# A change to a kernel

A Trainium2 kernel in raw Bass. Each change is traced through the code before it is run; then its result is given, and at the end why.

## The inputs

From the reference program:

~~~python
D_MODEL = 1024
BATCH = 1
SEQ = 512
DEPTH = 2
DEC_BATCH = 8
DEC_SEQ = 8
PAST_LEN = 2048
PAGE_SIZE = 128
N_A_LAYERS = DEPTH // 2
N_B_LAYERS = DEPTH - N_A_LAYERS
A_EXPAND = 128
A_HEADS = D_MODEL // A_EXPAND
A_DK = A_EXPAND
A_DV = D_MODEL // A_HEADS
A_CHUNK = 64
B_HEADS = 16
B_HEAD_DIM = D_MODEL // B_HEADS
Q_BLOCK = 128
D_FF = ((8 * D_MODEL // 3 + 255) // 256) * 256
RMS_EPS = 1e-6
MASK_VALUE = -1e30
MIN_F = 1e-30
kernel_name = 'hgrn2_fox_yoco_step'
F32 = jnp.float32
_drawn_inputs = setup_inputs
def setup_inputs(seed: int = 0) -> dict:
    key = jax.random.key(seed)
    ks = jax.random.split(key, 24)
    n_pages = PAST_LEN // PAGE_SIZE
    n_used = DEC_BATCH * n_pages
    n_pool = (5 * n_used + 3) // 4
    res = (2 * DEPTH) ** -0.5
    sd = D_MODEL ** -0.5
    def nrm(k, shape, s):
        return s * jax.random.normal(k, shape, F32)
    def gain(k, shape):
        return 1.0 + 0.05 * jax.random.normal(k, shape, F32)
    page_table = jax.random.permutation(ks[6], n_pool)[:n_used].reshape(DEC_BATCH, n_pages).astype(jnp.int32)
    return {
        'x_prompt': nrm(ks[0], (BATCH, SEQ, D_MODEL), 1.0),
        'x_sample': nrm(ks[1], (DEC_BATCH, DEC_SEQ, D_MODEL), 1.0),
        'state_hgrn': nrm(ks[2], (N_A_LAYERS, DEC_BATCH, A_HEADS, A_DK, A_DV), 0.5),
        'cache_k': nrm(ks[3], (n_pool, PAGE_SIZE, B_HEADS, B_HEAD_DIM), 1.0),
        'cache_v': nrm(ks[4], (n_pool, PAGE_SIZE, B_HEADS, B_HEAD_DIM), 1.0),
        'cache_logf': jax.nn.log_sigmoid(3.0 + jax.random.normal(ks[5], (n_pool, PAGE_SIZE, B_HEADS), F32)),
        'page_table': page_table,
        'a_norm': gain(ks[7], (N_A_LAYERS, D_MODEL)),
        'a_w_in': nrm(ks[8], (N_A_LAYERS, D_MODEL, 2 * A_HEADS * A_DK + 2 * A_HEADS * A_DV), sd),
        'a_lb': nrm(ks[9], (N_A_LAYERS, A_HEADS * A_DK), 0.5),
        'a_onorm': gain(ks[10], (N_A_LAYERS, A_DV)),
        'a_w_out': nrm(ks[11], (N_A_LAYERS, A_HEADS * A_DV, D_MODEL), sd * res),
        'kv_norm': gain(ks[12], (D_MODEL,)),
        'w_kvf': nrm(ks[13], (D_MODEL, 2 * B_HEADS * B_HEAD_DIM + B_HEADS), sd),
        'b_f': 3.0 + nrm(ks[14], (B_HEADS,), 0.1),
        'k_norm': gain(ks[15], (B_HEAD_DIM,)),
        'b_norm': gain(ks[16], (N_B_LAYERS, D_MODEL)),
        'b_wq': nrm(ks[17], (N_B_LAYERS, D_MODEL, B_HEADS * B_HEAD_DIM), sd),
        'q_norm': gain(ks[18], (N_B_LAYERS, B_HEAD_DIM)),
        'b_wo': nrm(ks[19], (N_B_LAYERS, B_HEADS * B_HEAD_DIM, D_MODEL), sd * res),
        'ffn_norm': gain(ks[20], (DEPTH, D_MODEL)),
        'w_gate_up': nrm(ks[21], (DEPTH, D_MODEL, 2 * D_FF), sd),
        'w_down': nrm(ks[22], (DEPTH, D_FF, D_MODEL), (D_FF ** -0.5) * res),
    }
def setup_inputs(seed=0):
    import zlib
    import numpy as np
    out = dict(_drawn_inputs(seed))
    spreads = {}
    factors = {'cache_logf': 2.934, 'a_onorm': 3.198, 'b_norm': 8.0, 'q_norm': 8.0}
    for name, (base, spread) in spreads.items():
        noise = np.random.default_rng([zlib.crc32(name.encode()), seed]).standard_normal(out[name].shape)
        drawn = base * np.exp(spread * noise) if base else spread * noise
        out[name] = __import__('jax').numpy.asarray(drawn.astype(out[name].dtype))
    for name, factor in factors.items():
        out[name] = (out[name] * factor).astype(out[name].dtype)
    return out
~~~

## The kernel

This version passes the check below. Parts that the changes do not touch are left out, as marked.

~~~python
from contextlib import ExitStack
import numpy as np
import concourse.bass as bass
from concourse import mybir
F32 = mybir.dt.float32
F32R = mybir.dt.float32r
I32 = mybir.dt.int32
ACT = mybir.ActivationFunctionType
ALU = mybir.AluOpType
AX = mybir.AxisListType
P = 128
D = 1024
KD = D // P
SEQ = 512
NB, NQ = 8, 8
NS = NB * NQ
T = SEQ + NS
HALF = T // 2
H = 8
BH, DH = 16, 64
# ... lines 21 to 24 left out
EPS = 1e-6
MIN_F = 1e-30
MASK = -1e30
LEVELS = 7
BEGUN = 7
SLEVELS = 3
def split_masks(n, levels):
    s, t = np.arange(n)[:, None], np.arange(n)[None, :]
    out = [(s >> (l + 1) == t >> (l + 1)) & ((s >> l) & 1 == 0) & ((t >> l) & 1 == 1) for l in range(levels)]
    out.append(s == t)
    return np.stack(out, axis=1).astype(np.float32)
def shape_constants():
    i = np.arange(P)
    hq = i[:, None]
    row_head = i // 32 * 2 + i // 16 % 2 * 8 + i // NQ % 2
    c = {
        "c_ident": np.eye(P),
        "c_ones": np.ones((2, PAST + NQ)),
        "c_mean": np.full((P, P), 1.0 / P),
        "c_headmean": (i[:, None] // DH == i[None, :] // DH) / DH,
        "c_tri": (i[:, None] <= i[None, :]),
        "c_causal": np.where(i[None, :] <= i[:, None], 0.0, MASK),
        "c_scausal": np.where(np.arange(NQ)[None, :] <= hq % NQ, 0.0, MASK),
        "c_headrow": np.tile(np.arange(BH)[:, None] == row_head[None, :], (2, 1)),
        "c_rowsel": (i[:, None, None] // 8 == row_head[None, None, :]) * (i[:, None, None] % 4 == np.arange(4)[None, :, None]),
        "c_pickq": (i[:, None, None, None] // 16 % 2 == np.arange(2)[None, :, None, None])
# ... lines 51 to 57 stand in the diff
        "c_newtri": ((i[:NS, None] // NQ == i[None, :NS] // NQ) & (i[:NS, None] <= i[None, :NS])),
    }
    c = {k: np.ascontiguousarray(v, dtype=np.float32) for k, v in c.items()}
    c["c_pickq"] = c["c_pickq"].reshape(P, -1)
    return c
class Core:
    def __init__(self, nc, stack):
        self.nc, self.stack, self.open = nc, stack, []
    def sb(self, stack, name, shape, dt=F32):
        return stack.enter_context(self.nc.sbuf_tensor(name, shape, dt))
    def page(self, sp, b, p):
        at = b * PAGES + p
        return sp.value_load(self.table[0:1, at:at + 1], min_val=0, max_val=self.n_pool - 1)
    def weights(self, stack, name):
        tile = lambda n, dt: stack.enter_context(self.nc.sbuf_tensor(name + n, [P, KF, P], dt, side="right"))
        self.ring = tile("wraw", F32), tile("wh", F32R), tile("wl", F32R)
    def both(self, stack, name, shape):
        rounded = self.sb(stack, name, shape, F32R)
        size = shape[1] * shape[2]
        return rounded, self.nc.alloc_sbuf_tensor_at(name + "_plain", [P, size], F32, offset=self.nc.sbuf_base - 4 * size)
    def sem(self, name):
        self.open.append(self.nc.alloc_semaphore(name=name))
        return self.open[-1]
    def retire(self):
        self.nc.clear_and_free_semaphores(self.open)
        self.nc.all_engine_barrier()
# ... lines 84 to 86 left out
class FirstNorm:
    def __init__(self, k, st, gain, room):
# ... lines 89 to 93 left out
        self.rows, self.mean = [late[:, 0], late[:, 1], kept[:, 0], kept[:, 1], new], k.sb(st, "x_mean", [P, 5])
# ... lines 95 to 98 left out
        self.squared, self.logged, self.rooted, self.even, self.odd, self.turned, self.weighed, self.high, self.low, self.rawed, self.raw = (
            k.sem("x_" + n) for n in ("squared", "logged", "rooted", "even", "odd", "turned", "weighed", "high", "low", "rawed", "raw"))
# ... lines 101 to 168 left out
                                  k.ident[0:n, 0:n])
            mm.then_inc(self.turned, 1)
    def bank(self, c):
        return 2 * c if c < 4 else 2
    def banks(self, c):
        n, _ = self.tokens(c)
        return self.k.ps[:, self.bank(c):self.bank(c) + (1 if c == 4 else 2), :].rearrange("p a (f n) -> p (a f) n", n=n)
    def vector(self, dve, first_weights):
        k = self.k
        dve.memset(self.one, 1.0).then_inc(self.set, 1)
        dve.memset(self.warm, 1.0).then_inc(self.set, 1)
        gains = k.ps[:, 6:8, :].rearrange("p a (f n) -> p (a f) n", n=P)
        dve.wait_ge(self.spread, 2)
        for c in range(5):
            n, _ = self.tokens(c)
            dve.wait_ge(self.loaded[c], 16)
            dve.tensor_tensor(self.scaled[0:n, c], self.rows[c][0:n], gains[0:n], ALU.mult).then_inc(self.weighed, 1)
        dve.wait_ge(self.rooted, 2)
        for c in (0, 2, 4):
            n, _ = self.tokens(c)
            dve.wait_ge(self.weighed, c + 1)
            dve.tensor_scalar(self.scaled[0:n, c], self.scaled[0:n, c], self.mean[0:n, c:c + 1], None, ALU.mult).then_inc(self.even, 1)
        first_weights()
        for c in range(5):
            _, cols = self.tokens(c)
# ... lines 194 to 203 stand in the diff
            for c in range(4):
                mm = pe.transpose(k.ps[:, bank, c * P:(c + 1) * P], self.rows[c][:, f, :], k.ident[:])
        else:
            for g in range(KD):
                mm = pe.transpose(k.ps[:, bank, g * NS:(g + 1) * NS], self.rows[4][0:NS, g, :], k.ident[0:NS, 0:NS])
        mm.then_inc(self.rawed, 1)
    def raw_copy(self, act, f):
        k = self.k
        act.wait_ge(self.rawed, f + 1)
        if f < KD:
            ins = act.activation(k.xT[:, f, 0:SEQ], k.ps[:, self.raw_bank(f), :], ACT.Copy)
        else:
            ins = act.activation(k.xT[:, :, SEQ:T], k.ps[:, self.raw_bank(f), :].rearrange("p (f n) -> p f n", f=KD), ACT.Copy)
        ins.then_inc(self.raw, 1)
def hgrn_layer(k, gain, next_weights):
    nc, ps = k.nc, k.ps
    names = ("high", "low", "used", "evicted", "squashed", "floored", "keyed", "ones", "prefix", "suffix", "early", "late", "decayed", "even",
             "turned", "scored", "rowed", "keyrows", "picked", "attended", "placed", "masked", "read", "state", "advanced",
             "output", "squared", "meant", "logged", "rstd", "gain", "gated", "yhigh", "ylow", "consts", "sloaded", "pstored", "stored",
             "lbtop", "lbexp", "lbtotal", "lbdone")
    e = {n: k.sem("hg_" + n) for n in names}
    loaded = [k.sem(f"hg_loaded{s}") for s in range(2)]
    w = k.w["a_w_in"][0].rearrange("(k p) n -> p k n", p=P)
    UNITS = 4
    Q, F, V, G = range(UNITS)
    DIAG = 5
    widths = [T if l < SLEVELS else SEQ for l in range(LEVELS)]
    with ExitStack() as st:
        sb = lambda n, shape, dt=F32: k.sb(st, "hg_" + n, shape, dt)
        wraw, wh, wl = (r[:, 0:2 * KD, :].rearrange("p (s k) n -> p s k n", s=2) for r in k.ring)
        levels = sb("levels", [P, sum(widths)])
        first = FirstNorm(k, st, gain, levels)
        pre, suf = sb("pre", [P, T]), sb("suf", [P, T])
        keys, q, v, gate = sb("keys", [P, 2, T]), sb("q", [P, 2, T]), sb("v", [P, T]), sb("gate", [P, 2, T])
        qd, kd = sb("qd", [P, 2, T]), sb("kd", [P, T])
        last, slast = sb("last", [P, 2, 4]), sb("slast", [P, 2, NB])
        vt, kt = sb("vt", [P, 4, P]), sb("kt", [P, 4, P])
        svt, skt = sb("svt", [NS, P]), sb("skt", [NS, P])
        picked = k.ring[0][:, 2 * KD:KF, :].rearrange("p k n -> p (k n)").rearrange("p (b a n) -> p b a n", b=2, a=2)
        spicked = sb("spicked", [NS, 128])
# ... lines 244 to 256 stand in the diff
        xh, xl = k.fh[:, 0:KD, :], k.fh[:, KD:2 * KD, :]
        def parts(ap, l, width):
            return ap[:, 0:width].rearrange("p (a r b) -> p a r b", r=2, b=1 << l)
        def rows(c, n=1):
            return slice(32 * c, 32 * (c + n))
        with nc.Block() as block:
            @block.sync
            def _(sp):
                def load(n):
                    h, u = divmod(n, UNITS)
                    if n >= 2:
                        sp.wait_ge(e["low"], n - 1)
                    src = w[:, :, (u * H + h) * P:(u * H + h + 1) * P] if h < H else next_weights[:, :, u * P:(u + 1) * P]
                    sp.dma_start(wraw[:, n % 2], src).then_inc(loaded[n % 2], 16)
                def fetch_state(h):
                    if h > 0:
                        sp.wait_ge(e["advanced"], h)
                        sp.wait_ge(e["read"], h)
                    sp.dma_start(s0[:], k.state_hgrn[0, :, h].rearrange("b d v -> d b v")).then_inc(e["sloaded"], 16)
                def store(h):
                    sp.wait_ge(e["state"], 4 * h + 4)
                    sp.dma_start(k.out["hgrn_prompt"][0, 0, h], S[:, 3, :]).then_inc(e["pstored"], 16)
                    sp.wait_ge(e["advanced"], h + 1)
                    sp.dma_start(k.out["hgrn_sample"][0, :, h].rearrange("b d v -> d b v"), snew[:]).then_inc(e["stored"], 16)
                sp.dma_start(k.ident[:], k.w["c_ident"]).then_inc(first.consts, 16)
                first.loads(sp)
                load(0)
                load(1)
                first.late_loads(sp)
                for dst, src in ((pairs, "c_pairs"), (spairs, "c_spairs"), (quarter, "c_quarter"), (batch, "c_batch")):
                    sp.dma_start(dst[:], k.w[src]).then_inc(e["consts"], 16)
                for h in range(H):
                    load(UNITS * h + 2)
                    load(UNITS * h + 3)
                    if h >= 2:
                        store(h - 2)
                    if h >= 1:
# ... lines 294 to 299 stand in the diff
                sp.wait_ge(e["consts"], 64)
                sp.wait_ge(first.late, 16 * len(k.late_loads))
                sp.wait_ge(e["pstored"], 16 * H)
                sp.wait_ge(e["stored"], 16 * H)
            @block.tensor
            def _(pe):
                def unit(h, u):
                    n = UNITS * h + u
                    if n > 0:
                        pe.wait_ge(e["evicted"], n)
                    pe.wait_ge(e["low"], n + 1)
                    if n == 0:
                        pe.wait_ge(first.low, 3)
                    for half in ((0,), (1,)) if n == 0 else ((0, 1),):
                        if half == (1,):
                            pe.wait_ge(first.low, 5)
                        for t in range(KD):
                            for i, (wt, at) in enumerate(((wh, k.xh), (wh, k.xl), (wl, k.xh))):
                                for a in half:
                                    mm = pe.matmul(ps[:, a, 0:HALF], wt[:, n % 2, t, :], at[:, t, a * HALF:(a + 1) * HALF],
                                                   start=t == 0 and i == 0, stop=t == KD - 1 and i == 2)
                    mm.then_inc(e["used"], 1)
                def tile(out, a, b):
                    return pe.matmul(out, a, b, start=True, stop=True, skip_group_check=True)
                def scores(h):
                    kk, qq = keys[:, h % 2], q[:, h % 2]
                    pe.wait_ge(e["decayed"], h + 1)
                    pe.wait_ge(e["evicted"], UNITS * h + V + 1)
                    if h > 0:
# ... lines 329 to 335 stand in the diff
                        pe.transpose(ps[:, turns[h], c * P:(c + 1) * P], v[:, c * P:(c + 1) * P], k.ident[:])
                        pe.transpose(ps[:, turns[h] + 1, c * P:(c + 1) * P], kd[:, c * P:(c + 1) * P], k.ident[:])
# ... lines 338 to 343 stand in the diff
                    for a in range(4):
                        for l in range(DIAG + 1):
                            for c in range(4):
                                cols = slice(a * P + 32 * c, a * P + 32 * (c + 1))
                                left, right = (kk, qq) if l == DIAG else (x[l], x[l])
                                at = a % 2 * 192 + l * 32
                                tile(ps[rows(c), 2 + a // 2, at:at + 32], left[:, cols], right[:, cols])
                        for c in (0, 2):
                            s = a * P + 32 * c
                            tile(ps[rows(c), 4, a * 96:a * 96 + 32], x[5][:, s:s + 32], x[5][:, s + 32:s + 64])
                        for c in (0, 1):
                            s = a * P + 32 * c
                            tile(ps[rows(c), 4, a * 96 + 32:a * 96 + 96], x[6][:, s:s + 32], x[6][:, a * P + 64:(a + 1) * P])
                    for l in range(SLEVELS + 1):
                        for c in range(2):
                            cols = slice(SEQ + 32 * c, SEQ + 32 * (c + 1))
                            left, right = (kk, qq) if l == SLEVELS else (x[l], x[l])
                            mm = tile(ps[rows(c), 2, 384 + l * 32:384 + (l + 1) * 32], left[:, cols], right[:, cols])
                    mm.then_inc(e["scored"], 1)
                def states(h):
                    pe.wait_ge(e["rowed"], h + 1)
                    pe.wait_ge(e["keyrows"], h + 1)
                    pe.wait_ge(e["masked"], h + 1)
# ... lines 367 to 373 stand in the diff
                    pe.wait_ge(e["attended"], h + 1)
                    pe.wait_ge(e["placed"], h + 1)
                    pe.wait_ge(e["state"], 4 * h + 4)
                    pe.wait_ge(e["sloaded"], 16 * h + 16)
                    for c in range(4):
                        pe.matmul(ps[:, 4, c * P:(c + 1) * P], vt[:, c, :], att[:, c, :], start=True, stop=c == 0)
                        if c > 0:
                            pe.matmul(ps[:, 4, c * P:(c + 1) * P], S[:, c - 1, :], qd[:, h % 2, c * P:(c + 1) * P], start=False, stop=True)
                    pe.matmul(ps[:, 5, 0:NS], svt[:], satt[:], start=True, stop=True)
                    for b in range(NB):
                        for r in (slice(0, 64), slice(64, P)):
                            mm = pe.matmul(ps[r, 5, b * NQ:(b + 1) * NQ], s0[:, b, r], qd[:, h % 2, SEQ + b * NQ:SEQ + (b + 1) * NQ],
                                           start=False, stop=True, skip_group_check=True)
                    mm.then_inc(e["read"], 1)
                def means(h):
                    pe.wait_ge(e["squared"], h + 1)
                    pe.wait_ge(e["advanced"], h + 1)
                    if h == H - 1:
                        pe.wait_ge(e["logged"], h)
                    for a in range(2):
                        mm = pe.matmul(ps[:, 6 + a, 0:HALF], k.mean[:], outs[h][1][:, a * HALF:(a + 1) * HALF], start=True, stop=True)
                    mm.then_inc(e["meant"], 1)
                def next_unit(first_head, end):
                    n = UNITS * H
                    for t in range(first_head, end):
                        pe.wait_ge(e["ylow"], t + 1)
# ... lines 400 to 435 left out
            def _(act):
# ... lines 437 to 445 left out
                def forget(h):
# ... lines 447 to 450 left out
                    if h >= 1:
                        act.wait_ge(e["decayed"], h)
# ... lines 453 to 458 left out
                def even_keys(h):
                    act.wait_ge(e["keyed"], h + 1)
                    act.wait_ge(e["scored"], h)
                    act.activation(parts(x[0], 0, T)[:, :, 0, :], parts(keys[:, h % 2], 0, T)[:, :, 0, :], ACT.Copy
                                   ).then_inc(e["even"], 1)
                def token_rows(h):
# ... lines 465 to 467 left out
                    act.activation(vt[:].rearrange("p c n -> p (c n)"), ps[:, turns[h], :], ACT.Copy)
                    act.activation(kt[:].rearrange("p c n -> p (c n)"), ps[:, turns[h] + 1, :], ACT.Copy)
                    act.wait_ge(e["scored"], h + 1)
                    act.activation(svt[:], ps[0:NS, 4, 384:512], ACT.Copy).then_inc(e["rowed"], 1)
                def far_blocks(h):
                    far = ps[:, 4, 0:384].rearrange("p (a n) -> p a n", a=4)
                    act.wait_ge(e["scored"], h + 1)
                    act.wait_ge(e["attended"], h + 1)
                    for c in (0, 2):
                        act.activation(att[rows(c), :, 32 * (c + 1):32 * (c + 2)], far[rows(c), :, 0:32], ACT.Copy)
                    act.activation(att[0:64, :, 64:P], far[0:64, :, 32:96], ACT.Copy).then_inc(e["placed"], 1)
# ... lines 479 to 493 left out
                def head_high(h):
                    act.wait_ge(e["gated"], h + 1)
                    act.activation(xh[:, h, :], outs[h][0][:], ACT.Copy).then_inc(e["yhigh"], 1)
                first.scalar(act)
                act.wait_ge(e["lbtop"], 1)
                act.activation(lb_p[:], lb_d[:], ACT.Exp).then_inc(e["lbexp"], 1)
                for p in range(H):
                    evict(p, Q, q[:, p % 2], ACT.Copy)
                    split(UNITS * p + 2)
                    if p >= 2:
                        head_rstd(p - 2)
                    forget(p)
                    split(UNITS * p + 3)
                    if p >= 2:
                        head_high(p - 2)
                    if p >= 1:
                        token_rows(p - 1)
                    even_keys(p)
                    if p >= 1:
                        far_blocks(p - 1)
                    evict(p, V, v[:], ACT.Copy)
                    split(UNITS * p + 4)
                    evict(p, G, gate[:, p % 2], ACT.Silu)
                    split(UNITS * p + 5)
                    if p >= 1:
                        head_out(p - 1)
# ... lines 520 to 536 stand in the diff
                    pool.wait_ge(e["high"], n + 1)
                    pool.tensor_tensor(wl[:, n % 2], wraw[:, n % 2], wh[:, n % 2].bitcast(F32), ALU.subtract).then_inc(e["low"], 1)
                def ones(h):
                    if h > 0:
                        pool.wait_ge(e["decayed"], h)
# ... lines 542 to 549 stand in the diff
                pool.wait_ge(e["consts"], 64)
                for p in range(H + 1):
                    if p < H:
                        low(UNITS * p + 2)
                        ones(p)
# ... lines 555 to 560 stand in the diff
            @block.vector
            def _(dve):
                STEPS = LEVELS + 1
                def lower_bound():
                    dve.wait_ge(first.late, 16 * len(k.late_loads))
                    dve.tensor_scalar(k.qn8[:], k.qn[:], DH ** -0.5, None, ALU.mult)
                    dve.tensor_tensor(lb_d[:], k.a_lb[:], k.a_lb[:], ALU.subtract).then_inc(e["lbtop"], 1)
                    dve.wait_ge(e["lbexp"], 1)
                    dve.reciprocal(lb_r[:], lb_p[:]).then_inc(e["lbtotal"], 1)
                    dve.wait_ge(e["lbtotal"], 1)
                    dve.tensor_tensor(lb_q[:], lb_p[:], lb_r[:], ALU.mult).then_inc(e["lbtotal"], 1)
                    dve.wait_ge(e["lbtotal"], 2)
                    dve.tensor_tensor(k.lb[:, :, 0], lb_q[:], lb_q[:], ALU.subtract).then_inc(e["lbtotal"], 1)
                    dve.wait_ge(e["lbtotal"], 3)
                    dve.tensor_scalar(k.lb[:, :, 1], k.lb[:, :, 0], -1.0, 1.0, ALU.mult, ALU.add).then_inc(e["lbdone"], 1)
                def floor(h):
                    dve.wait_ge(e["floored"], h + 1)
                    dve.tensor_scalar(pre[:], pre[:], MIN_F, None, ALU.max).then_inc(e["prefix"], 1)
                def total(l, second, width):
                    half = parts(pre[:], l, width)[:, :, 1 if second else 0, (1 << l) - 1:1 << l]
                    return half.broadcast_to([P, width >> (l + 1), 1 << l])
                def widen(h, l):
                    width = T if l < SLEVELS else SEQ
                    first, second = (parts(r[:], l, width)[:, :, i, :] for i, r in ((0, suf), (1, pre)))
                    dve.wait_ge(e["prefix"], STEPS * h + l + 1)
                    if l == 0:
                        dve.wait_ge(e["ones"], h + 1)
                        dve.tensor_copy(first, second).then_inc(e["suffix"], 1)
                    else:
                        dve.wait_ge(e["suffix"], LEVELS * h + l)
                        dve.wait_ge(e["early"], (LEVELS - 1) * h + l)
                        dve.tensor_tensor(first, first, total(l, True, width), ALU.mult).then_inc(e["suffix"], 1)
                    dve.wait_ge(e["late"], LEVELS * h + l + 1)
                    dve.wait_ge(e["suffix"], LEVELS * h + l + 1)
                    dve.tensor_tensor(second, second, total(l, False, width), ALU.mult).then_inc(e["prefix"], 1)
                def weigh(h, l):
                    late, early = (parts(x[l], l, widths[l])[:, :, i, :] for i in (1, 0))
                    if l > 0:
                        dve.wait_ge(e["suffix"], LEVELS * h + l)
                        dve.tensor_tensor(early, parts(keys[:, h % 2], l, widths[l])[:, :, 0, :],
                                          parts(suf[:], l, widths[l])[:, :, 0, :], ALU.mult).then_inc(e["early"], 1)
                    dve.wait_ge(e["prefix"], STEPS * h + l + 1)
                    dve.tensor_tensor(late, parts(q[:, h % 2], l, widths[l])[:, :, 1, :],
                                      parts(pre[:], l, widths[l])[:, :, 1, :], ALU.mult).then_inc(e["late"], 1)
                def decays(h, first, end):
                    if first == 0:
                        dve.wait_ge(e["scored"], h)
# ... lines 608 to 611 left out
                def carried(h):
                    dve.wait_ge(e["suffix"], LEVELS * (h + 1))
                    dve.tensor_tensor(kd[:], keys[:, h % 2], suf[:], ALU.mult)
# ... lines 615 to 618 left out
                    dve.tensor_tensor(qd[:, h % 2], q[:, h % 2], pre[:], ALU.mult)
                    dve.tensor_copy(last[:, h % 2, :], pre[:, P - 1:SEQ:P])
                    dve.tensor_copy(slast[:, h % 2, :], pre[:, SEQ + NQ - 1:T:NQ]).then_inc(e["decayed"], 1)
                def attend(h):
                    wide = lambda ap, n: ap.unsqueeze(2).broadcast_to([ap.shape[0], ap.shape[1], n])
                    dve.wait_ge(e["scored"], h + 1)
# ... lines 625 to 628 left out
                    dve.tensor_copy(skt[:], ps[0:NS, 3, 384:512]).then_inc(e["keyrows"], 1)
                    for b in range(2):
                        dve.tensor_tensor(picked[:, b], ps[:, 2 + b, 0:384].rearrange("p (a n) -> p a n", a=2),
                                          pairs[:].unsqueeze(1).broadcast_to([P, 2, 192]), ALU.mult).then_inc(e["picked"], 1)
                    dve.tensor_tensor(spicked[:], ps[0:NS, 2, 384:512], spairs[:], ALU.mult).then_inc(e["picked"], 1)
# ... lines 634 to 640 left out
                    for c in range(4):
                        dve.tensor_tensor(att[:, c, :].rearrange("p (a n) -> p a n", a=4),
                                          blocks[:, c, :].unsqueeze(1).broadcast_to([P, 4, 32]), wide(quarter[:], 32), ALU.mult)
                    dve.wait_ge(e["picked"], 5 * h + 5)
                    dve.tensor_tensor(satt[:].rearrange("p (a n) -> p a n", a=2), sblocks[:].unsqueeze(1).broadcast_to([NS, 2, 32]),
                                      wide(quarter[0:NS, 0:2], 32), ALU.mult).then_inc(e["attended"], 1)
                def carry(h):
# ... lines 648 to 650 left out
                    for c in range(4):
# ... lines 652 to 654 left out
                        else:
                            dve.wait_ge(e["state"], 4 * h + c)
                            ins = dve.scalar_tensor_tensor(S[:, c, :], S[:, c - 1, :], last[:, h % 2, c:c + 1], u, ALU.mult, ALU.add)
                        ins.then_inc(e["state"], 1)
                def advance(h):
# ... lines 660 to 662 left out
                    for b in range(NB):
                        ins = dve.scalar_tensor_tensor(snew[:, b, :], s0[:, b, :], slast[:, h % 2, b:b + 1],
                                                       ps[:, turns[h] + b // 4, b % 4 * P:(b % 4 + 1) * P], ALU.mult, ALU.add)
                    ins.then_inc(e["advanced"], 1)
                def head_gate(h):
                    o, rs = outs[h]
                    dve.wait_ge(e["rstd"], h + 1)
                    dve.scalar_tensor_tensor(rs[:], rs[:], k.onorm[:, 0:1], gate[:, h % 2], ALU.mult, ALU.mult).then_inc(e["gain"], 1)
                    dve.wait_ge(e["gain"], h + 1)
                    dve.tensor_tensor(o[:], o[:], rs[:], ALU.mult).then_inc(e["gated"], 1)
# ... lines 673 to 702 left out
class PastDecay:
# ... lines 704 to 709 left out
        self.turned, self.rows, self.arows, self.summed, self.offset, self.negated, self.anegated, self.high, self.low, self.stored = (
            k.sem("pd_" + n) for n in ("turned", "rows", "arows", "summed", "offset", "negated", "anegated", "high", "low", "stored"))
        self.cum, self.new, self.newparted, self.newstored = (k.sem("pd_" + n) for n in ("cum", "new", "newparts", "newstored"))
    def load_pages(self, sp):
        k = self.k
        sp.dma_start(self.pages[:], k.w["page_table"].rearrange("b p -> (b p)").unsqueeze(1)).then_inc(self.pages_loaded, 16)
# ... lines 716 to 719 left out
    def room(self, st, x_at):
# ... lines 721 to 725 left out
        self.off, self.lnew = k.sb(st, "pd_off", [P, PAGES + 1]), k.sb(st, "pd_lnew", [P, NQ])
        self.cum2, self.cnew = k.sb(st, "pd_cum", [P, 2, NQ]), k.sb(st, "pd_cnew", [P, 2, NQ])
        self.newparts = k.sb(st, "pd_newparts", [P, 2, NQ], F32R)
# ... lines 729 to 732 left out
    def load_new(self, sp, logs_stored):
        sp.wait_ge(logs_stored, 32)
        for b in range(NB):
# ... lines 736 to 747 left out
    def load_shift(self, sp):
        sp.wait_ge(self.newstored, 32)
        for c in range(4):
            for a in range(2):
                at = a * DH + c * 2 * NQ
                sp.dma_start(self.shift[32 * c + 16 * a:32 * c + 16 * a + 16, :], self.k.new_decay[:, at:at + 2 * NQ].rearrange("b n -> n b"),
# ... lines 754 to 779 left out
    def spread(self, g):
        return (self.lf.rearrange("t p (b h) -> t h b p", h=BH)[:, 4 * g:4 * g + 4],
                self.bank(g).rearrange("t (h b p) -> t h b p", h=4, b=NB))
    def quarter(self, ap, g):
# ... lines 784 to 788 left out
    def act_high(self, act, g):
# ... lines 790 to 795 left out
        act.activation(self.quarter(self.parts[:, 0], g), self.quarter(self.neg, g), ACT.Copy).then_inc(self.high, 1)
    def pool_low(self, pool, g):
        pool.wait_ge(self.high, g + 1)
        pool.tensor_tensor(self.quarter(self.parts[:, 1], g), self.quarter(self.neg, g), self.quarter(self.parts[:, 0], g).bitcast(F32),
# ... lines 800 to 804 left out
    def dve_negate(self, dve, g):
# ... lines 806 to 812 left out
        if g % 2 == 0:
            dve.scalar_tensor_tensor(self.quarter(self.neg, g).rearrange("p (a n) -> p a n", a=4),
                                     self.bank(g).rearrange("p (a n) -> p a n", a=4), -1.0,
                                     self.off[:, 4 * g:4 * g + 4].unsqueeze(2).broadcast_to([P, 4, P]), ALU.mult, ALU.add).then_inc(self.negated, 1)
# ... lines 817 to 822 left out
    def pool_new(self, pool):
        pool.wait_ge(self.newloaded, 16 * NB)
# ... lines 825 to 827 left out
        while step < NQ:
# ... lines 829 to 831 left out
            pool.tensor_tensor(tile[:, 1 - at, step:NQ], tile[:, at, step:NQ], tile[:, at, 0:NQ - step], ALU.add).then_inc(self.new, 1)
# ... lines 833 to 837 left out
        pool.tensor_scalar(self.cnew[:, 1, :], self.cnew[:, 0, :], -1.0, None, ALU.mult).then_inc(self.cum, 1)
# ... lines 839 to 843 left out
class Pages:
# ... lines 845 to 847 left out
    STEPS = NB * PAGES // 2
    def __init__(self, k):
# ... lines 850 to 854 left out
        while len(self.order) < 2 * NB * PAGES:
# ... lines 856 to 862 left out
        first, pages = (2 * n - lag, 2) if n < self.STEPS else (last - lag + 4 * (n - self.STEPS), 4)
# ... lines 864 to 871 left out
    def load(self, sp, l, number=None):
# ... lines 873 to 880 left out
def attention(k, kf, qf, vrows, oT, past, pages, row_stored, room):
    nc, ps = k.nc, k.ps
    e = {n: k.sem("at_" + n) for n in (
        "const", "fixed", "selected", "filled", "scored", "saved", "mx", "max", "exp", "sum", "inv", "queries", "tailed",
        "vnew", "mixed", "om", "newrows", "selloaded", "headed")}
    u = {n: k.sem("pa_" + n) for n in (
        "const", "rounded", "ones", "qhigh", "khigh", "qlow", "klow", "rows", "scored", "max", "exp", "inv", "scaled", "mixed", "done")}
# ... lines 888 to 894 left out
    TILE, VW = 2 * 2 * NQ, 2 * P
    U = 8
    FIRST_UNIT, PAIR_STEPS, PARTS_AT, OUT_AT, TAIL_AT = 15, 7, 4, 5, 6
    def exp_step(c, half):
        return SEQ_STEPS * (c + 1) + (half if c < NB - 1 else 0)
    def prob_step(c, half):
        return SEQ_STEPS * (c + 1) + (2 if c < NB - 1 else 1) + half
# ... lines 902 to 911 left out
    for n in range(LAST + 1):
# ... lines 913 to 918 left out
        for c in range(NB):
# ... lines 920 to 925 left out
        for c in range(NB):
# ... lines 927 to 942 left out
        first, at[0] = at[0], at[0] + (size + 31) // 32 * 32
# ... lines 944 to 958 left out
    rowl, rown = put("rowl", [2 * BH, P], F32R), put("rown", [2 * BH, NB, NQ], F32R)
    scausal, pickq = put("scausal", [P, NQ]), put("pickq", [P, 2 * C * NQ])
    mx, tot, nm, total, inv = (put(n, [P, w]) for n, w in (("mx", G + 1), ("tot", 3), ("nm", 1), ("total", 1), ("inv", 2)))
    stail, ptail = put("stail", [P, NQ]), put("ptail", [P, NQ])
# ... lines 963 to 968 left out
    vn, ptt, headrow = room[0:NQ, 0:D], room[0:NQ, D:D + P], room[0:2 * BH, D + P:D + 2 * P]
# ... lines 970 to 973 left out
    def packed(b, r):
        t = qp[DH * r:DH * (r + 1), b % 2]
        return bass.AP(t.tensor, t.offset + r * NQ, [list(t.ap[0]), [C * TILE + 2 * NQ, 2], [TILE, C], [1, NQ]])
    def query(b, r):
        return qs[DH * r:DH * (r + 1), :, b * NQ:(b + 1) * NQ].rearrange("p (a j) n -> p a j n", a=2)
# ... lines 979 to 984 left out
    with nc.Block() as block:
        @block.sync
        def _(sp):
# ... lines 988 to 999 left out
            def row(b):
                if b >= 2:
                    sp.wait_ge(e["scored"], SEQ_STEPS * (b - 1))
# ... lines 1003 to 1008 left out
            def unit_rows(j):
                if j == 0:
                    sp.wait_ge(u["ones"], 2)
                else:
                    sp.wait_ge(u["scored"], U * j)
                sp.dma_start(qb[DH + 2:DH + 4].bitcast(F32), k.cum_prompt[0:2, 2 * j:2 * j + 2]).then_inc(u["rows"], 16)
                sp.dma_start(kb[DH:DH + 2].bitcast(F32), k.cum_prompt[2:4, 2 * j:2 * j + 2]).then_inc(u["rows"], 16)
            def next_weights(n):
                if n == 0:
                    sp.wait_ge(e["scored"], KSTEPS)
# ... lines 1019 to 1036 left out
            for n in range(LAST + AHEAD):
                b = (n - AHEAD + 1) // SEQ_STEPS + 1
                if (n - AHEAD + 1) % SEQ_STEPS == 0 and 2 <= b < NB:
# ... lines 1040 to 1043 left out
                for c in range(NB):
# ... lines 1045 to 1052 left out
        def _(pe):
# ... lines 1054 to 1067 left out
            def scores(n):
# ... lines 1069 to 1086 left out
                mm.then_inc(e["scored"], 1)
            def tail(b):
# ... lines 1089 to 1095 left out
                pe.matmul(bank[:, 0:NQ], rowl[:], rown[:, b, :], start=True, stop=False, skip_group_check=True)
                pe.matmul(bank[:, 0:NQ], k.ident[:], scausal[:], start=False, stop=False, skip_group_check=True)
                for a in range(2):
                    for c in range(C):
                        mm = pe.matmul(bank[tile(c), 0:NQ], qp[:, b % 2, C * a + c, :], ks[:, C * a + c, b * NQ:(b + 1) * NQ],
# ... lines 1101 to 1109 left out
            def new_probabilities(c):
                n = ring["new", c]
                reuse(n)
                pe.transpose(ring_bank(n)[0:NQ, 0:P], ptail[:], k.ident[:]).then_inc(e["filled"], 1)
# ... lines 1114 to 1131 left out
            def pick(c):
# ... lines 1133 to 1135 left out
                for a in range(2):
                    mm = pe.matmul(ring_bank(n)[:, a * C * NQ:(a + 1) * C * NQ], om[:, a * P:(a + 1) * P],
                                   pickq[:, a * C * NQ:(a + 1) * C * NQ], start=True, stop=True)
                mm.then_inc(e["filled"], 1)
            def unit_score(w):
# ... lines 1141 to 1156 left out
                pe.matmul(out, qb[:, a, i * P:(i + 1) * P], kb[:, a, 0:n], start=False, stop=True).then_inc(u["scored"], 1)
# ... lines 1158 to 1175 left out
            for n in range(LAST + 1):
# ... lines 1177 to 1183 left out
                for c in range(NB):
# ... lines 1185 to 1190 left out
                for c in range(NB):
# ... lines 1192 to 1205 left out
        def _(act):
            def key(n, f):
                x = ring["key", n, f]
                act.wait_ge(e["filled"], x + 1)
                if n > 0:
                    act.wait_ge(e["scored"], n)
                act.activation(kt[:, f, :], ring_bank(x), ACT.Copy).then_inc(copied["act"], 1)
            def save(group):
                b, g = divmod(group, G)
                act.wait_ge(e["scored"], 2 * group + 2)
# ... lines 1216 to 1235 left out
            def query_high(j):
                if j == 0:
                    act.wait_ge(row_stored, 128)
                else:
                    act.wait_ge(u["scored"], U * j)
# ... lines 1241 to 1263 left out
            for n in range(LAST + 1):
# ... lines 1265 to 1278 left out
                for c in range(NB):
# ... lines 1280 to 1285 left out
                for c in range(NB):
# ... lines 1287 to 1303 left out
        def _(pool):
            raw, high, low = (r[:, 0:2 * KD, :] for r in k.ring)
# ... lines 1306 to 1308 left out
            for j in range(KD):
                if j > 0:
                    pool.wait_ge(u["scored"], U * j)
# ... lines 1312 to 1324 left out
            pool.tensor_tensor(low, raw, high.bitcast(F32), ALU.subtract).then_inc(nextw["low"], 1)
        @block.vector
        def _(dve):
            def key(n, f):
                x = ring["key", n, f]
                dve.wait_ge(e["filled"], x + 1)
                if n > 0:
                    dve.wait_ge(e["scored"], n)
# ... lines 1333 to 1343 left out
            def tail(b):
# ... lines 1345 to 1348 left out
                dve.tensor_scalar(stail[:], ring_bank(n)[:, 0:NQ], past.shift[:, b:b + 1], None, ALU.add).then_inc(e["tailed"], 1)
# ... lines 1350 to 1353 left out
            def queries(b):
                if b >= 2:
                    dve.wait_ge(e["scored"], SEQ_STEPS * (b - 1))
# ... lines 1357 to 1365 left out
            def new_probabilities(c):
# ... lines 1367 to 1370 left out
                dve.tensor_copy(ptt, ring_bank(n)[0:NQ, 0:P]).then_inc(copied["dve"], 1)
# ... lines 1372 to 1378 left out
            def outputs(c):
# ... lines 1380 to 1383 left out
                dve.scalar_tensor_tensor(om[:], ps[:, MIX_BANK, 0:VW], inv[:, c % 2:c % 2 + 1], rowhead[:], ALU.mult, ALU.mult).then_inc(e["om"], 1)
            def finish(c):
                n = ring["pick", c]
                dve.wait_ge(e["filled"], n + 1)
                dve.tensor_copy(oT[:].rearrange("p (j n) -> p j n", j=J)[:, :, c * NQ + SEQ:(c + 1) * NQ + SEQ],
                                ring_bank(n)[:, 0:J * NQ].rearrange("p (j n) -> p j n", j=J)).then_inc(copied["dve"], 1)
            def unit_max(w):
                n, s = width(w), slice(w % U, w % U + 1)
                dve.wait_ge(u["scored"], w + 1)
# ... lines 1393 to 1395 left out
            def unit_scale(w):
# ... lines 1397 to 1402 left out
                dve.tensor_scalar(upr[:, w % 2, 0:n], upr[:, w % 2, 0:n], uinv[:, s], None, ALU.mult).then_inc(u["scaled"], 1)
# ... lines 1404 to 1413 left out
            for n in range(LAST + 1):
                t, turned = unit_pair(n), unit_pair(n - 1)
                for c in range(NB):
# ... lines 1417 to 1427 left out
                for c in range(NB):
# ... lines 1429 to 1434 left out
                for c in range(NB):
# ... lines 1436 to 1447 left out
                if n % SEQ_STEPS == 2 and 2 <= n // SEQ_STEPS + 1 < NB:
# ... lines 1449 to 1460 left out
def trunk(k, name, gains, layer, w_first, split=None, heads=None, ready=0, begun=0, small=None, spilled=False):
    nc, ps, gain = k.nc, k.ps, gains[f"ffn{layer}"]
# ... lines 1463 to 1496 left out
    with ExitStack() as st:
        sb = lambda n, shape, dt=F32: k.sb(st, f"{name}_{n}", shape, dt)
# ... lines 1499 to 1517 left out
        with nc.Block() as block:
# ... lines 1519 to 1692 left out
            def _(dve):
                def weigh(n):
# ... lines 1695 to 1698 left out
                    dve.tensor_tensor(part(wraw, n), part(wraw, n), rows[:].unsqueeze(2).broadcast_to([P, KD, width(n)]), ALU.mult
# ... lines 1700 to 1708 left out
                def low(f):
                    dve.wait_ge(e["xhigh"], f + 1)
                    x, high, rest = k.xT[:, f % KD, :], k.xh[:, f % KD, :].bitcast(F32), k.xl[:, f % KD, :]
                    if f < KD:
                        dve.scalar_tensor_tensor(rest, x, gain[:, f:f + 1], high, ALU.mult, ALU.subtract).then_inc(e["xlow"], 1)
# ... lines 1714 to 1720 left out
                def scale_gate(n):
# ... lines 1722 to 1727 left out
                    dve.tensor_tensor(halves(gate[:, i % 2, :]), out(n), halves(rstd[:]), ALU.mult).then_inc(e["gated"], 1)
# ... lines 1729 to 1731 left out
                    dve.tensor_tensor(gate[:, i % 2, :], gate[:, i % 2, :], rstd[:], ALU.mult).then_inc(e["scaled"], 1)
                def multiply(n):
# ... lines 1734 to 1740 left out
                    dve.tensor_tensor(halves(prod[:]), halves(gate[:, i % 2, :]), out(n), ALU.mult).then_inc(e["product"], 1)
# ... lines 1742 to 1776 left out
class AttentionInputs:
    def __init__(self, k, row_stored, past, pages):
# ... lines 1779 to 1784 left out
        self.raw = fl[:, 10 * D + 2 * T:10 * D + 4 * T].rearrange("p (a n) -> p a n", a=2)
# ... lines 1786 to 1873 left out
        k, e, ps = self.k, self.e, self.k.ps
# ... lines 1875 to 1932 left out
    def scalar(self, act, n):
        k, e, ps, sq, c4 = self.k, self.e, self.k.ps, self.sq, self.c4
# ... lines 1935 to 1954 left out
        if self.head(n):
# ... lines 1956 to 1959 left out
            act.activation(self.raw[:, g % 2, :], self.flat(n), ACT.Square).then_inc(e["squared"], 1)
            act.wait_ge(e["squared"], g + 1)
            act.activation(self.sqh[:, g % 2, :], self.raw[:, g % 2, :], ACT.Copy).then_inc(e["sqhigh"], 1)
# ... lines 1963 to 1981 left out
    def copy_out(self, dve, n, out, rstd, used, count, freed):
# ... lines 1983 to 1985 left out
        if which == "f":
            dve.tensor_tensor(halves(self.z), out, halves(rstd[0:BH, :]), ALU.mult).then_inc(e["fz"], 1)
            dve.wait_ge(e["fz"], 1)
        elif which == "v":
            if j >= 2:
                dve.wait_ge(e["valturned"], j - 1)
            dve.tensor_tensor(halves(self.v[:, j % 2, :]), out, halves(rstd[:]), ALU.mult).then_inc(e["vcopied"], 1)
            dve.wait_ge(e["vcopied"], j + 1)
        else:
            dve.tensor_tensor(halves(self.flat(n)), out, halves(rstd[:]), ALU.mult).then_inc(e["copied"], 1)
            dve.wait_ge(e["copied"], n)
        dve.sem_inc(freed, 1)
    def vector(self, dve, n):
        k, e, ps, c4 = self.k, self.e, self.k.ps, self.c4
# ... lines 2000 to 2019 left out
        if self.head(last) and (last - 1) % self.group == self.group - 1:
            for i in range(last - self.group + 1, last + 1):
                gain = k.qn8 if self.units[i][0] == "q" else k.kn
                dve.wait_ge(e["rstd"], i)
                dve.scalar_tensor_tensor(self.flat(i), self.flat(i), gain[:, 0:1], self.sq[:, (i - 1) % self.group, :], ALU.mult, ALU.mult
                                         ).then_inc(e["scaled"], 1)
        if self.head(n):
# ... lines 2027 to 2030 left out
            dve.tensor_tensor(self.sql[:, g % 2, :], self.raw[:, g % 2, :], self.sqh[:, g % 2, :].bitcast(F32), ALU.subtract
# ... lines 2032 to 2039 left out
OUTS = [("y_prompt", (1, SEQ, D)), ("y_sample", (NB, NQ, D)), ("hgrn_prompt", (1, 1, H, P, P)),
        ("k_prompt", (1, SEQ, BH, DH)), ("v_prompt", (1, SEQ, BH, DH)), ("logf_prompt", (1, SEQ, BH)),
        ("hgrn_sample", (1, NB, H, P, P)), ("k_sample", (NB, NQ, BH, DH)), ("v_sample", (NB, NQ, BH, DH)),
        ("logf_sample", (NB, NQ, BH))]
def program(nc, a, outs):
    with ExitStack() as stack:
# ... lines 2046 to 2048 left out
        sb = lambda name, shape, dt=F32: k.sb(stack, name, shape, dt)
        k.ps = stack.enter_context(nc.psum_tensor("ps", [P, 8, 512], F32))
# ... lines 2051 to 2057 left out
        k.neg_decay = nc.dram_tensor("neg_decay", [NB * BH, 2, PAST], F32).ap()
        k.neg_new = nc.dram_tensor("neg_new", [2, NB * BH, NQ], F32).ap()
        k.x_spill = nc.dram_tensor("x_spill", [P, KD * T], F32).ap()
        k.new_decay = nc.dram_tensor("new_decay", [NB, BH * NQ], F32).ap()
# ... lines 2062 to 2066 left out
        k.table = sb("table", [1, NB * PAGES], I32)
        k.late_loads = [(k.table[:], a["page_table"].rearrange("b p -> (b p)").unsqueeze(0)), (k.mean[:], a["c_mean"]),
# ... lines 2069 to 2110 left out
def kernel(**inputs):
# ... lines 2112 to 2114 left out
    arrays = {n: np.ascontiguousarray(inputs[n]) for n in _INS}
    arrays.update(shape_constants())
    arrays["c_eps"] = np.full((P, 1), EPS, np.float32)
# ... lines 2118 to 2123 left out
~~~

## The check

Each version is built for the chip and then run in the instruction-level simulator with its race detector on. The run must end, and the outputs must be finite and agree with the reference within bounds. A version can fail by a data race, a semaphore race, a deadlock, NaN or inf, wrong values, a read of memory that it has not written, or a refusal by the build. The simulator fills memory that was never written with NaN and refuses most reads of bytes that still belong to an earlier tile.

## Change 1, to the kernel above

~~~diff
--- before.py
+++ after.py
@@ -51,7 +51,7 @@
                    * (i[:, None, None, None] // 32 == np.arange(4)[None, None, :, None])
                    * (i[:, None, None, None] % NQ == np.arange(NQ)[None, None, None, :]),
         "c_rowhead": np.tile(np.repeat(i[:, None] // NQ % 2 == np.arange(2)[None, :], DH, axis=1), (1, 2)),
-        "c_batch": np.arange(NS)[:, None] // NQ == np.arange(NB)[None, :],
+        "c_batch": np.arange(NS)[:, None] // NQ % 4 == np.arange(4)[None, :],
         "c_quarter": hq // 32 == np.arange(4)[None, :],
         "c_pairs": np.tile(split_masks(32, 5).reshape(32, -1), (4, 1)),
         "c_spairs": np.tile(split_masks(32, SLEVELS).reshape(32, -1), (2, 1)),
@@ -194,10 +194,10 @@
             dve.wait_ge(self.high, c + 1)
             dve.tensor_tensor(k.xl[:, :, cols], self.banks(c), k.xh[:, :, cols].bitcast(F32), ALU.subtract).then_inc(self.low, 1)
     def raw_bank(self, f):
-        return f % 2 + (0 if f < 4 else 2)
+        return f if f < 4 else f % 2 + 2
     def raw_turn(self, pe, f):
         k = self.k
-        if f >= 2:
+        if f >= 4:
             pe.wait_ge(self.raw, f - 1)
         bank = self.raw_bank(f)
         if f < KD:
@@ -244,13 +244,13 @@
         blocks, sblocks = sb("blocks", [P, 4, 32]), sb("sblocks", [NS, 32])
         att, satt = sb("att", [P, 4, P]), sb("satt", [NS, NS])
         S, s0 = sb("S", [P, 4, P]), sb("s0", [P, NB, P])
-        vm = sb("vm", [NS, NB, P])
+        vm = sb("vm", [NS, 4, P])
         snew = k.fh_plain[:, 2 * KD * T + 2 * D:2 * KD * T + 3 * D].rearrange("p (b n) -> p b n", b=NB)
         o, rs = sb("o", [P, T]), sb("rs", [P, T])
         outs = [(o, rs)] * (H - 1) + [(pre, suf)]
         turns = [6] * (H - 1) + [0]
         pairs, spairs = (k.fh_plain[0:n, 2 * KD * T + 3 * D + at:2 * KD * T + 3 * D + at + w] for n, at, w in ((P, 0, 192), (NS, 192, 128)))
-        quarter, batch = sb("quarter", [P, 4]), sb("batch", [NS, NB])
+        quarter, batch = sb("quarter", [P, 4]), sb("batch", [NS, 4])
         lb_d, lb_p, lb_r, lb_q = (sb("lb_" + n, [P, KD]) for n in "dprq")
         starts = [sum(widths[:l]) for l in range(LEVELS)]
         x = [levels[:, starts[l]:starts[l] + widths[l]] for l in range(LEVELS)]
@@ -294,6 +294,7 @@
                         fetch_state(h - 1)
                     load(UNITS * h + 4)
                     load(UNITS * h + 5)
+                sp.wait_ge(e["scored"], H)
                 store(H - 2)
                 fetch_state(H - 1)
                 store(H - 1)
@@ -329,7 +330,7 @@
                         if turns[h] == 6:
                             pe.wait_ge(e["logged"], h)
                         else:
-                            pe.wait_ge(first.raw, 4)
+                            pe.wait_ge(first.raw, 2)
                         pe.wait_ge(e["keyrows"], h)
                         pe.wait_ge(e["squared"], h)
                     for c in range(4):
@@ -338,6 +339,8 @@
                     pe.transpose(ps[0:NS, 4, 384:512], v[:, SEQ:T], k.ident[:])
                     pe.transpose(ps[0:NS, 3, 384:512], kd[:, SEQ:T], k.ident[:]).then_inc(e["turned"], 1)
                     pe.wait_ge(e["even"], h + 1)
+                    if turns[h] != 6:
+                        pe.wait_ge(first.raw, 4)
                     if h > 0:
                         pe.wait_ge(e["attended"], h)
                         pe.wait_ge(e["placed"], h)
@@ -367,7 +370,7 @@
                     for c in range(4):
                         pe.matmul(ps[:, 5, c * P:(c + 1) * P], kt[:, c, :], vt[:, c, :], start=True, stop=True)
                     for g in range(2):
-                        mm = pe.matmul(ps[:, turns[h] + g, :], skt[:], vm[:, 4 * g:4 * g + 4, :].rearrange("p b v -> p (b v)"),
+                        mm = pe.matmul(ps[:, turns[h] + g, :], skt[rows(g)], vm[rows(g)].rearrange("p b v -> p (b v)"),
                                        start=True, stop=True)
                     mm.then_inc(e["output"], 1)
                 def outputs(h):
@@ -520,17 +523,16 @@
                 for f in range(4):
                     first.raw_copy(act, f)
                 token_rows(H - 1)
+                far_blocks(H - 1)
                 head_rstd(H - 2)
-                far_blocks(H - 1)
                 for f in (4, 5):
                     first.raw_copy(act, f)
                 head_out(H - 1)
                 head_high(H - 2)
                 head_rstd(H - 1)
-                for f in (6, 7):
+                head_high(H - 1)
+                for f in (6, 7, 8):
                     first.raw_copy(act, f)
-                head_high(H - 1)
-                first.raw_copy(act, 8)
             @block.gpsimd
             def _(pool):
                 def low(n):
@@ -542,8 +544,8 @@
                     pool.memset(parts(suf[:], 0, T)[:, :, 1, :], 1.0).then_inc(e["ones"], 1)
                 def mask_values(h):
                     pool.wait_ge(e["rowed"], h + 1)
-                    pool.tensor_tensor(vm[:], svt[:].unsqueeze(1).broadcast_to([NS, NB, P]),
-                                       batch[:].unsqueeze(2).broadcast_to([NS, NB, P]), ALU.mult).then_inc(e["masked"], 1)
+                    pool.tensor_tensor(vm[:], svt[:].unsqueeze(1).broadcast_to([NS, 4, P]),
+                                       batch[:].unsqueeze(2).broadcast_to([NS, 4, P]), ALU.mult).then_inc(e["masked"], 1)
                 pool.wait_ge(first.even, 3)
                 low(0)
                 low(1)
@@ -555,6 +557,8 @@
                         low(UNITS * p + 3)
                     if p >= 1:
                         mask_values(p - 1)
+                    if p == H - 1:
+                        pool.wait_ge(e["decayed"], H)
                     if p < H:
                         low(UNITS * p + 4)
                         low(UNITS * p + 5)
~~~

### Trace

**1. The hunks, in order.**
- `c_batch` becomes [64, 4], with a 1 where the sequence index modulo 4 equals the column.
- `raw_bank(f)` becomes 0,1,2,3 for f = 0..3, then 2,3,2,3,2 for f = 4..8. `raw_turn` now waits on `self.raw` only for f >= 4.
- `vm` becomes [64, 4, 128] and `batch` [64, 4].
- The sync queue gains `sp.wait_ge(e["scored"], H)` before `store(H - 2)`.
- In `scores(H-1)`, the first wait on `first.raw` drops from 4 to 2. A wait for 4 is added after the transposes and the `even` wait.
- `states` contracts `skt[rows(g)]` with `vm[rows(g)]`, 32 partitions each.
- The ACT tail places `far_blocks(H-1)` before `head_rstd(H-2)`, and `head_high(H-1)` before raw copies 6, 7, 8.
- The pool multiply in `mask_values` takes the [64, 4, 128] shapes.
- The pool waits for `decayed` >= 8 when p = 7.

**2. Do the new masks give the same sample states?** Token i belongs to sequence i // 8. For g = 0, `rows(0)` is partitions 0..31, sequences 0..3, and column block j keeps tokens with i // 8 = j. For g = 1, partitions 32..63 hold sequences 4..7, and (i // 8) % 4 = j selects sequence 4 + j. The output is 4 × 128 = 512 columns, one bank. `advance` reads `ps[:, turns[h] + b // 4, b % 4 * P:...]`, which is the same layout. The terms dropped were all multiplied by zero, so the values agree.

**3. Are those operands legal?** Both operands start at partition 32g, so stationary and moving share a row group, and each covers 32 partitions. The two row tiles write banks `turns[h]` and `turns[h] + 1`. The Trainium skill's TensorE page warns that different row tiles may not share a bank at once; here they do not. It also states that matmuls complete in program order, so the single `output` increment on the last one covers both. The pool operands lie in SBUF and all have shape [64, 4, 128]; their writers, `svt` by ACT and `batch` by DMA, are waited for through `rowed` and `consts` 64.

**4. Do the raw turns protect each other?** f = 4 takes bank 2, last used by f = 2, and waits raw >= 3, which is copies 0..2. f = 5 takes bank 3 after f = 3 and waits raw >= 4. f = 6 waits 5, covering copy 4; f = 7 waits 6, covering copy 5; f = 8 takes bank 2 and waits 7, covering copy 6. Among the raw turns the counts are right.

**5. What else uses banks 2 and 3 around f = 2 and 3?** Earlier, the scores of head 6 sit there, read by `attend(6)`. The order of `raw_turn` against `outputs(6)`, which waits `attended` 7, lies in left-out lines, so this side stays open. Later, `scores(7)` writes them. PE is in order, and `scores(7)` still contains `pe.wait_ge(first.raw, 4)`, so raw turns 0..3 must stand before `scores(7)` on PE; otherwise that wait could never be met.

**6. Is the content of bank 3 copied out before `scores(7)` writes it?** `raw_turn(3)` fills `ps[:, 3, 0:512]` with four transposes. ACT reads the whole bank in `act.activation(k.xT[:, f, 0:SEQ], k.ps[:, self.raw_bank(f), :], ACT.Copy)` and raises raw to 4. In `scores(7)`, `turns[7]` is 0, so PE runs:
- waits `decayed` 8, `evicted` 31, raw 2, `keyrows` 7, `squared` 7;
- eight transposes into banks 0 and 1;
- `pe.transpose(ps[0:NS, 4, 384:512], v[:, SEQ:T], ...)`;
- `pe.transpose(ps[0:NS, 3, 384:512], kd[:, SEQ:T], ...)`;
- wait `even` 8, and only then wait raw 4.

The fourth item writes bank 3, partitions 0..63, columns 384..511, inside the range that copy 3 reads. Raw >= 2 proves only copies 0 and 1. The later raw 4 wait comes after the write.

**7. Could another wait order copy 3 before that transpose?** On ACT, copies 0..3 follow the p = 7 trip, with `evict(7, ...)`, `even_keys(7)` and `head_out(6)` all earlier in the queue. `squared` 7 counts heads 0..6, so it places `head_out(6)` before PE's write but not copy 3, which stands behind it. `evicted` 31 is likewise from before the copies. `keyrows` 7 comes from `attend(6)` on DVE. `decayed` 8 comes from `carried(7)`, whose printed waits are on the `suffix` chain, fed by ACT work on head 7's keys, before the raw copies. None of the printed waits passes through raw 3 or 4. `token_rows(7)` stands after copy 3 on ACT, but it waits on PE's `turned`, which is the opposite direction. Thus PE's write and ACT's read of bank 3 are unordered. Before the change the turns used banks 0 and 1, and raw 4 stood ahead of every transpose.

**8. Is it a conflict for the hardware too?** The PSUM page of the skill says a TensorE write and a ScalarE read in one bank and quadrant at once raise a collision. Here quadrants 0 and 1 overlap, and the bytes overlap as well: an early write would replace tokens 384..511 of x feature block 3 with `kd` rows.

**9. Can the added waits hang?** Sync: `scored` 8 needs `placed` 7, `attended` 7 and `squared` 7, whose state fetch for head 6 is issued in trip h = 7, before the wait. Loads 32 and 33 are also issued before it. Pool: at p = 7, `low(30)`, `low(31)` and `mask_values(6)` precede the `decayed` 8 wait, and units 28..31 need `low` up to 32 increments only; no cycle shows.

**10. Can the ACT reorder hang?** `far_blocks(7)` waits `attended` 8. If DVE ran `head_gate(6)` first it would need the `rstd` behind it; DVE's tail order is left out, so this is undecided. For `head_high(7)` before copy 6: the old order already put `head_rstd(7)`, which needs `means(7)`, before copy 6, so `means(7)` precedes `raw_turn(8)` on PE. No cycle appears there.

**11. Weighing.** The printed lines settle one fault: the `kd` transpose into bank 3 is guarded by raw 2 although copy 3 needs raw 4. It needs no unusual schedule to be unordered, and a race detector that checks ordering should report it even if the copy often wins in time. The DVE tail is only a possible deadlock. The forecast is a data race on PSUM bank 3 between PE and ACT.

Verdict before the run: it fails with a data race (chance of passing: 8 in 100).

### Result

The version failed with a data race.

~~~text
PsumBankConflict: PSUM bank conflict (core 0): PE WRITE(ps) and the earlier Activation READ(ps) both use PSUM bank 3, partitions 0-31, and nothing orders them: the earlier instruction is Activation instruction #208 and engine PE is only synchronized with Activation instructions through #206.
Prior Instruction I-3819 : ACT Activation wait:S[x_rawed]>=4 out=[dt.float32@xT_set+1728:[[4608, 128], [1, 512]]] in=[dt.float32@ps_set+1536:[[4096, 128], [1, 512]], 0, 1, 0] func=ActivationFunctionType.Copy  update:S[x_raw]++1
Current Instruction I-3132 :  PE Matmult out=[dt.float32@ps_set+1920:[[4096, 64], [1, 128]]] in=[dt.float32@ident_set:[[128, 128], [1, 128]], dt.float32@hg_kd_set+512:[[576, 128], [1, 64]]] start_tensor_calc=True stop_tensor_calc=True is_transpose=True tile_size=(128, 64) tile_position=(0, 0)  update:S[hg_turned]++1
~~~

## Trying a fix

Step 6 found this fault: Activation #208, waiting `x_rawed` >= 4 and writing `xT_set+1728`, is raw copy 3; PE is synchronized only through #206, copy 1. The repair must put raw 4 before PE's `kd` transpose at `ps_set+1920`.

~~~diff
--- before.py
+++ after.py
@@ -338,8 +338,8 @@
                         pe.transpose(ps[:, turns[h] + 1, c * P:(c + 1) * P], kd[:, c * P:(c + 1) * P], k.ident[:])
                     pe.transpose(ps[0:NS, 4, 384:512], v[:, SEQ:T], k.ident[:])
+                    if turns[h] != 6:
+                        pe.wait_ge(first.raw, 4)
                     pe.transpose(ps[0:NS, 3, 384:512], kd[:, SEQ:T], k.ident[:]).then_inc(e["turned"], 1)
                     pe.wait_ge(e["even"], h + 1)
-                    if turns[h] != 6:
-                        pe.wait_ge(first.raw, 4)
                     if h > 0:
                         pe.wait_ge(e["attended"], h)
~~~

Raw 4 now precedes the first write of head 7 into bank 3 and still precedes the scores in bank 2. Banks 0 and 1 need only raw 2, so the eight transposes keep their early start. The moved wait closes no cycle, since copies 0 to 3 need only earlier raw turns. The remaining risk is a fault that this one hid, chiefly a deadlock from the new order of `far_blocks(H - 1)` and `head_rstd(H - 2)`, because DVE's tail is left out. Chance of passing: 77 in 100.

The patched version passed the check.

The run confirms that raw 4 ahead of the `kd` transpose ends the race, and that the order feared in the forecast does not hang in the simulator; the patched version was not run on a chip. The patch cures the fault and gives up only the overlap of that transpose with copies 2 and 3. The sentence that the repair must put raw 4 before that transpose is too strict: `raw_bank` could instead move turn 3 out of bank 3, if the waits for the bank it moves to are set to match (not run). "need only earlier raw turns" is false: ACT reaches the copies after its p = 7 trip.

## Why change 1 failed

The deciding rule is in the message and the Trainium skill's PSUM page: a TensorE write and a ScalarE read of one bank and quadrant need ordering. In the kernel before change 1 these turns used banks 0 and 1, and the wait for copy 3 stood before every transpose of `scores(7)`. A chip could be harmed by a collision, or by `kd` rows overwriting x data before it is copied (not run).

The trace in hindsight. The forecast before the run of change 1 was right, and steps 6 and 7 decided it. One attribution is false: step 3 credits the TensorE page with the warning about row tiles sharing a bank, but it stands on the PSUM page; the step's conclusion is unaffected. Step 5 (raw turns against head 6's use of banks 2 and 3) and step 10 (the DVE tail against the ACT reorder) rested on left-out lines; step 7 took the `squared` increment and part of the `decayed` chain from left-out lines too. The patched version keeps the new banks, the ACT order and the added sync and pool waits, so in the simulator the doubts of steps 5, 9 and 10 end without a race or hang.

To carry over. When a change moves PSUM staging to other banks, or moves or splits a wait, list every write to each new bank, small corner transposes included. Check that each write by one engine is ordered after the earlier reads by another engine in the same bank and 32-partition quadrant, by a wait ahead of it or by a chain of waits.
